# A change to a kernel

A Trainium2 kernel in raw Bass. Each change is traced through the code before it is run; then its result is given, and at the end why.

## The inputs

From the reference program:

~~~python
D_MODEL = 1024
BATCH = 1
SEQ = 1024
DEPTH = 1
DEC_BATCH = 8
DEC_SEQ = 4
PAST_LEN = 4096
PAGE_SIZE = 128
A_HEADS = 8
A_KDIM = 128
A_VDIM = D_MODEL // A_HEADS
A_KW = A_HEADS * A_KDIM
A_VW = A_HEADS * A_VDIM
A_CHUNK = 64
B_QHEADS = 16
B_KVHEADS = 2
B_HDIM = 64
B_GROUP = B_QHEADS // B_KVHEADS
B_QW = B_QHEADS * B_HDIM
B_KVW = B_KVHEADS * B_HDIM
WINDOW = 128
EPS = 1e-6
NEG = -1e30
SPLITS = (A_KW, A_KW, A_VW, A_VW, B_QW, B_KVW, B_KVW, B_QW, D_MODEL, D_MODEL)
IN_COLS = A_KW + A_KW + A_VW + A_VW + B_QW + B_KVW + B_KVW + B_QW + D_MODEL + D_MODEL
kernel_name = "hgrn2_swa_sink_gated_hybrid_step"
_drawn_inputs = setup_inputs
def setup_inputs(seed: int = 0) -> dict:
    key = jax.random.key(seed)
    ks = jax.random.split(key, 16)
    L = min(WINDOW, PAST_LEN)
    f32 = jnp.float32
    return {
        "x_prompt": jax.random.normal(ks[0], (BATCH, SEQ, D_MODEL), f32),
        "x_sample": jax.random.normal(ks[1], (DEC_BATCH, DEC_SEQ, D_MODEL), f32),
        "state_hgrn": 0.5 * jax.random.normal(ks[2], (DEPTH, DEC_BATCH, A_HEADS, A_KDIM, A_VDIM), f32),
        "cache_k": jax.random.normal(ks[3], (DEPTH, DEC_BATCH, L, B_KVHEADS, B_HDIM), f32),
        "cache_v": jax.random.normal(ks[4], (DEPTH, DEC_BATCH, L, B_KVHEADS, B_HDIM), f32),
        "norm_in": 1.0 + 0.02 * jax.random.normal(ks[5], (DEPTH, D_MODEL), f32),
        "w_in": jax.random.normal(ks[6], (DEPTH, D_MODEL, IN_COLS), f32) * D_MODEL ** -0.5,
        "lb_logits": 0.5 * jax.random.normal(ks[7], (DEPTH + 1, A_KW), f32),
        "a_gnorm": 1.0 + 0.02 * jax.random.normal(ks[8], (DEPTH, A_VDIM), f32),
        "b_sinks": 0.5 * jax.random.normal(ks[9], (DEPTH, B_QHEADS), f32),
        "w_pa": jax.random.normal(ks[10], (DEPTH, A_VW, D_MODEL), f32) * A_VW ** -0.5,
        "w_pb": jax.random.normal(ks[11], (DEPTH, B_QW, D_MODEL), f32) * B_QW ** -0.5,
        "w_out": jax.random.normal(ks[12], (DEPTH, D_MODEL, D_MODEL), f32) * D_MODEL ** -0.5,
        "norm_final": 1.0 + 0.02 * jax.random.normal(ks[13], (D_MODEL,), f32),
    }
def setup_inputs(seed=0):
    import zlib
    import numpy as np
    out = dict(_drawn_inputs(seed))
    spreads = {}
    factors = {'a_gnorm': 22.662, 'b_sinks': 200.0, 'norm_final': 20.54, 'w_pb': 4.859}
    for name, (base, spread) in spreads.items():
        noise = np.random.default_rng([zlib.crc32(name.encode()), seed]).standard_normal(out[name].shape)
        drawn = base * np.exp(spread * noise) if base else spread * noise
        out[name] = __import__('jax').numpy.asarray(drawn.astype(out[name].dtype))
    for name, factor in factors.items():
        out[name] = (out[name] * factor).astype(out[name].dtype)
    return out
~~~

## The kernel

This version passes the check below. Parts that the changes do not touch are left out, as marked.

~~~python
from contextlib import ExitStack
import concourse.bass as bass
from concourse import mybir
F32 = mybir.dt.float32
F32R = mybir.dt.float32r
I32 = mybir.dt.int32
ALU = mybir.AluOpType
ACT = mybir.ActivationFunctionType
P = 128
D = 1024
KT = D // P
SEQ = 1024
NB, DEC = 8, 4
NS = NB * DEC
T = SEQ + NS
NC = SEQ // P
SLOTS = 3
W = T // SLOTS
HEADS = 8
QH, HD = 16, 64
EPS = 1e-6
QU = 4
OFFSET = -1e33
CLAMP = 85.0
OFF = dict(q=0, f=1024, i=2048, z=3072, qb=4096, kb=5120, vb=5248, zb=5376, ga=6400, gb=7424)
class Steps:
    def __init__(self, order):
        self.base, self.names, self.now, total = {}, {}, {}, 0
        for phase, names, rounds, skip in order:
            assert len(set(names)) == len(names), phase
            self.base[phase], self.names[phase], self.now[phase] = total - skip, names, skip
            total += len(names) * rounds - skip
    def at(self, where, step):
        phase, i = where
        return i * len(self.names[phase]) + (self.base[phase] + self.names[phase].index(step) + 1)
    def tick(self, where, step):
        phase = where[0]
        want = self.names[phase][self.now[phase] % len(self.names[phase])]
        assert want == step, f"{phase}: {step} stands where {want} is due"
        self.now[phase] += 1
        return 1
class Blocks:
    def __init__(self, first, per, i):
        self.first, self.per, self.i = first, per, i
    def __call__(self, k):
        return (self.i * self.per + (self.first + k), (self.first + k) % 2,
                self.i * (self.per // 2) + (self.first + k) // 2)
def hybrid_step(nc, x_prompt, x_sample, state_hgrn, cache_k, cache_v, norm_in, w_in, lb_logits, a_gnorm,
# ... lines 49 to 65 left out
    act = Steps([
# ... lines 67 to 74 left out
        ("swa_l", exps + [f"pt{n}" for n in range(0, NC, 2)], 1, 0),
        ("swa_s", ["g0", "g1", "g2", "ct0", "es0_0", "es1_0"] + [f"p{u}" for u in range(4)] + ["pt", "g3", "g4", "g5"], 1, 0),
        ("gb", [f"g{n}" for n in range(6)], HEADS // 2 - 1, 0),
        ("split_b", tiles8("h"), 1, 0),
        ("split_m", tiles8("h"), 1, 0),
# ... lines 80 to 121 left out
    with ctx:
        def sb(name, shape, dt=F32, where=ctx):
            return where.enter_context(nc.sbuf_tensor(name, shape, dt))
        def sem(name):
            return ctx.enter_context(nc.semaphore(name))
        pj = [ctx.enter_context(nc.psum_tensor(f"pj{g}", [P, 512], F32)) for g in range(SLOTS)]
        ps_a, ps_b, ps_c, ps_d, ps_e = [ctx.enter_context(nc.psum_tensor(f"ps_{n}", [P, 512], F32)) for n in "abcde"]
# ... lines 129 to 171 left out
        S = sb("S", [P, NC, P], where=area)
        s0 = sb("s0", [P, NB, P], where=area)
        v_exp = sb("v_exp", [P, NB, P], where=area)
        E = sb("E", [P, NC + NB], where=area)
# ... lines 176 to 188 left out
        swa = ExitStack()
        zb = sb("zb", [P, T], where=swa)
        k_out = sb("k_out", [P, 2, P], where=swa)
        dist = sb("dist", [P, 2 * P], where=swa)
        bias = sb("bias", [P, 2, 2 * P], where=swa)
# ... lines 194 to 196 left out
        PT = sb("PT", [P, 3, 4, P], where=swa)
# ... lines 198 to 237 left out
        act_done, dve_done, pe_done, pool_done = sem("act_done"), sem("dve_done"), sem("pe_done"), sem("pool_done")
# ... lines 239 to 243 left out
        slopes_loaded, caches_loaded, bias_s_loaded = sem("slopes_loaded"), sem("caches_loaded"), sem("bias_s_loaded")
# ... lines 245 to 251 left out
        GA, KV, QZ, GB, PB = 33, 49, 50, 66, 74
# ... lines 253 to 270 left out
        block = ctx.enter_context(nc.Block())
        @block.sync
        def _(sp):
            def load(B, src, col):
                n, p, _ = B
                if not (isinstance(n, int) and n < 2):
                    sp.wait_ge(w_lo_ready, n - 1)
                for r in range(2):
                    sp.dma_start(w_raw[p][:, 4 * r:4 * r + 4, :], src[:, 4 * r:4 * r + 4, bass.ds(col, P)]).then_inc(w_loaded[p], 16)
            def token_rows(prompt, sample, t):
                return prompt[0, t * P:(t + 1) * P, :] if t < NC else sample.rearrange("b t d -> (b t) d")
            def load_tokens(t):
                sp.dma_start(x_t[t][0:tile_rows(t), :], token_rows(x_prompt, x_sample, t)).then_inc(x_loaded[t], 16)
            pro = Blocks(0, 1, 0)
            load_tokens(0)
            sp.dma_start(ident[:], c_ident).then_inc(consts_loaded, 16)
            sp.dma_start(rows[0:16, :], lb_logits.rearrange("l (h p) -> (l h) p", p=P)).then_inc(consts_loaded, 16)
            sp.dma_start(rows[16:17, :], a_gnorm).then_inc(consts_loaded, 16)
            sp.dma_start(g_row[:], norm_in.to_broadcast([P, D])).then_inc(g_loaded, 16)
            load_tokens(1)
            load(pro(0), w_in_v, OFF["f"])
            for t in range(2, NC + 1):
                load_tokens(t)
            load(pro(1), w_in_v, OFF["q"])
            load(pro(2), w_in_v, OFF["z"])
            sp.wait_ge(pe_done, pe.at(("pro", 0), f"xb{NC}"))
            sp.dma_start(causal[:], c_causal).then_inc(masks_loaded, 16)
            sp.dma_start(causal_s[:], c_causal_s).then_inc(masks_loaded, 16)
            sp.dma_start(batch_m[:], c_batch).then_inc(masks_loaded, 16)
            def head(i):
                B = head_blocks(i)
                now = now_of(i)
                if is_first(i):
                    sp.dma_start(s0[:], st_in[:, :, 0, :]).then_inc(s0_loaded, 16)
                load(B(0), w_in_v, i * P + OFF["i"])
                if is_last(i):
                    load(B(1), w_in_v, OFF["kb"])
                    load(B(2), w_in_v, OFF["ga"])
                    load(B(3), w_pa_v, 0)
                    load(B(4), w_in_v, OFF["ga"] + P)
                else:
                    load(B(1), w_in_v, i * P + (OFF["f"] + P))
                    load(B(2), w_in_v, i * P + (OFF["q"] + P))
                    load(B(3), w_in_v, i * P + (OFF["z"] + P))
                sp.wait_ge(dve_done, dve.at(now, "s8"))
                sp.dma_start(sp_out[:, bass.ds(i, 1), :], S[:, NC - 1:NC, :]).then_inc(sp_stored, 16)
                sp.wait_ge(dve_done, dve.at(now, "so1"))
                sp.dma_start(st_out[:, :, bass.ds(i, 1), :], s0[:].rearrange("p b (o v) -> p b o v", o=1)).then_inc(s0_stored, 16)
                if not is_last(i):
                    sp.wait_ge(s0_stored, i * 16 + 16)
                    sp.dma_start(s0[:].rearrange("p b (o v) -> p b o v", o=1), st_in[:, :, bass.ds(i + 1, 1), :]).then_inc(s0_loaded, 16)
            head(0)
            with nc.sync.Fori(1, HEADS - 1) as i:
                head(i)
            head(HEADS - 1)
            with nc.sync.Fori(1, HEADS - 1) as j:
                B = Blocks(GA, 2, j)
                load(B(1), w_pa_v, j * P)
                load(B(2), w_in_v, j * P + (OFF["ga"] + P))
            load(Blocks(GA, 2, HEADS - 1)(1), w_pa_v, (HEADS - 1) * P)
            load(Blocks(KV, 1, 0)(0), w_in_v, OFF["vb"])
            def load_pair(B, off, m):
                n, p, _ = B
                sp.wait_ge(w_lo_ready, n - 1)
                for r in range(2):
                    sp.dma_start(w_raw[p][:, :, r * HD:(r + 1) * HD],
                                 w_in_v[:, :, bass.ds(m * HD + (off + r * QH // 2 * HD), HD)]).then_inc(w_loaded[p], 16)
            qz = Blocks(QZ, 2, 0)
            load_pair(qz(0), OFF["qb"], 0)
            load_pair(qz(1), OFF["zb"], 0)
            sp.wait_ge(slot_done, SLOTS * KV)
            sp.dma_start(dist[:], c_dist).then_inc(slopes_loaded, 16)
            sp.dma_start(slopes[:], c_slopes[:, 0:QH]).then_inc(slopes_loaded, 16)
            sp.dma_start(pick[:], c_slopes[:, QH:QH + 8]).then_inc(slopes_loaded, 16)
            sp.dma_start(sinks[:], b_sinks.to_broadcast([P, QH])).then_inc(slopes_loaded, 16)
            for new, old in ((ck_sample, cache_k), (cv_sample, cache_v)):
                sp.dma_start(new[0, :, 0:P - DEC].rearrange("b t h d -> b (t h d)"),
                             old[0, :, DEC:P].rearrange("b t h d -> b (t h d)")).then_inc(caches_stored, 16)
            sp.wait_ge(act_done, act.at(("kv", 0), "ks"))
            sp.wait_ge(dve_done, dve.at(("kv", 0), "vt1"))
            sp.dma_start(ck_prompt[0, 0].rearrange("t h d -> t (h d)"), k_out[:, 0, :]).then_inc(caches_stored, 16)
            sp.dma_start(cv_prompt[0, 0].rearrange("t h d -> t (h d)"), v_tk[:, NC - 1, :]).then_inc(caches_stored, 16)
            for m in range(NB):
                rows_m = slice(DEC * m, DEC * (m + 1))
                sp.dma_start(ck_sample[0, m, P - DEC:P].rearrange("t h d -> t (h d)"), k_out[rows_m, 1, :]).then_inc(caches_stored, 16)
                sp.dma_start(cv_sample[0, m, P - DEC:P].rearrange("t h d -> t (h d)"), v_tk[rows_m, NC, :]).then_inc(caches_stored, 16)
            with nc.sync.Fori(0, HEADS - 1) as m:
                B = Blocks(QZ, 2, m)
                load_pair(B(2), OFF["qb"], m + 1)
                load_pair(B(3), OFF["zb"], m + 1)
            gb = Blocks(GB, 2, 0)
            load(gb(0), w_in_v, OFF["gb"])
            load(gb(1), w_in_v, OFF["gb"] + P)
            sp.wait_ge(pe_done, pe.at(("swa_l", 0), "t7"))
            sp.wait_ge(dve_done, dve.at(("swa_l", 0), "n15"))
            sp.dma_start(ck[:], cache_k[0].rearrange("b t h d -> t b (h d)")).then_inc(caches_loaded, 16)
            sp.dma_start(cv[:], cache_v[0].rearrange("b t h d -> t b (h d)")).then_inc(caches_loaded, 16)
            sp.dma_start(bias_s, c_bias_s).then_inc(bias_s_loaded, 16)
            def load_pb(B, col):
                n, p, _ = B
                sp.wait_ge(w_lo_ready, n - 1)
                for r in range(2):
                    sp.dma_start(w_raw[p][r * HD:(r + 1) * HD, :, :], w_pb_v[r, :, :, bass.ds(col, P)]).then_inc(w_loaded[p], 16)
            with nc.sync.Fori(0, 3) as j:
                B = Blocks(GB, 2, j)
                load(B(2), w_in_v, j * (2 * P) + (OFF["gb"] + 2 * P))
                load(B(3), w_in_v, j * (2 * P) + (OFF["gb"] + 3 * P))
            pb = Blocks(PB, 2, 0)
            load_pb(pb(0), 0)
            load_pb(pb(1), P)
            wo_chunks = [0, 1, 4, 2, 5, 3, 6, 7]
            def load_wo(n):
                if n == 0:
                    sp.wait_ge(dve_done, dve.at(("swa_s", 0), "h"))
                else:
                    sp.wait_ge(wo_lo_ready, n)
                sp.dma_start(wo_raw[:], w_out_v[:, :, bass.ds(wo_chunks[n] * P, P)]).then_inc(wo_loaded, 16)
            load_wo(0)
            for j in range(3):
                load_pb(Blocks(PB, 2, j)(2), (2 * j + 2) * P)
                load_pb(Blocks(PB, 2, j)(3), (2 * j + 3) * P)
                load_wo(2 * j + 1)
                load_wo(2 * j + 2)
            load_wo(7)
            sp.wait_ge(dve_done, dve.at(("split_m", 0), "l7"))
            sp.dma_start(g_fin[:], norm_final.rearrange("(o d) -> o d", o=1).to_broadcast([P, D])).then_inc(g_fin_loaded, 16)
            def load_x(t):
                r = P if t < NC else NS
                sp.dma_start(x_o[t % 3][0:r, :], token_rows(x_prompt, x_sample, t)).then_inc(xo_loaded[t % 3], 16)
            for t in range(3):
                load_x(t)
            for t in range(NC + 1):
                r = P if t < NC else NS
                sp.wait_ge(dve_done, dve.at(("out", 0), f"yn{t}"))
                sp.dma_start(token_rows(y_prompt, y_sample, t), y_o[t % 3][0:r, :]).then_inc(y_stored[t % 3], 16)
                if t + 3 < NC + 1:
                    load_x(t + 3)
            for n in range(3):
                sp.wait_ge(y_stored[n], 16 * 3)
            sp.wait_ge(sp_stored, 16 * HEADS)
            sp.wait_ge(s0_stored, 16 * HEADS)
            sp.wait_ge(caches_stored, 16 * (4 + 2 * NB))
        @block.gpsimd
        def _(g):
            def split_lo(B):
                n, p, _ = B
                g.wait_ge(w_hi_ready, n + 1)
                g.tensor_tensor(w_l[p][:], w_raw[p][:], w_h[p][:].bitcast(F32), ALU.subtract).then_inc(w_lo_ready, 1)
            pro = Blocks(0, 1, 0)
            g.memset(eps[:], EPS).then_inc(pool_done, pool.tick(("pro", 0), "eps"))
            for n in range(3):
                split_lo(pro(n))
            def head(i):
                B, now = head_blocks(i), now_of(i)
# ... lines 425 to 439 left out
            head(0)
            with nc.gpsimd.Fori(1, HEADS - 1) as i:
                head(i)
            head(HEADS - 1)
            with nc.gpsimd.Fori(1, HEADS) as j:
                B = Blocks(GA, 2, j)
# ... lines 446 to 449 left out
            with nc.gpsimd.Fori(0, HEADS - 1) as m:
                B = Blocks(QZ, 2, m)
                split_lo(B(4))
                split_lo(B(5))
            with nc.gpsimd.Fori(0, 4) as j:
                B = Blocks(GB, 2, j)
# ... lines 456 to 458 left out
            def wo_split_lo(n):
                c = wo_chunks[n]
                g.wait_ge(wo_hi_ready, n + 1)
                g.tensor_tensor(wo_at(c, 1), wo_raw[:], wo_at(c, 0).bitcast(F32), ALU.subtract).then_inc(wo_lo_ready, 1)
# ... lines 463 to 470 left out
        def _(a):
            pr = ("pro", 0)
            nc.scalar.preload_act_table_set("natural_log_exp_and_others")
            def split_hi(B):
                n, p, h = B
                a.wait_ge(w_loaded[p], h * 32 + 32)
                if not (isinstance(n, int) and n < 2):
                    a.wait_ge(slot_done, n * 3 - 3)
                a.activation(w_h[p][:], w_raw[p][:], ACT.Copy).then_inc(w_hi_ready, 1)
# ... lines 480 to 503 left out
            def sig(where, name, n_slot, g, out):
                a.wait_ge(slot_done, n_slot)
                a.activation(out[:, span(g)], pj[g][:, 0:W], ACT.Sigmoid).then_inc(act_done, act.tick(where, f"{name}{g}"))
            def copy(where, name, n_slot, g, out, scale=1.0):
                a.wait_ge(slot_done, n_slot)
                a.activation(out[:, span(g)], pj[g][:, 0:W], ACT.Copy, scale=scale).then_inc(act_done, act.tick(where, f"{name}{g}"))
            def log_f(where, i):
                nc.scalar.preload_act_table_set("natural_log_exp_and_others")
                a.wait_ge(act_done, act.at(where, "sf2"))
                a.activation(b[:], k[:], ACT.Ln, scale=oml[:, bass.ds(i, 1)], bias=lb[:, bass.ds(i, 1)]).then_inc(act_done, act.tick(where, "lnf"))
                nc.scalar.preload_act_table(ACT.Sigmoid)
# ... lines 515 to 536 left out
                def v_copy(g):
                    a.wait_ge(slot_done, B(0)[0] * 3 + (g + 1))
                    a.activation(vT[:, span(g)], pj[g][:, 0:W], ACT.Copy).then_inc(act_done, act.tick(now, f"v{g}"))
                def exp(name, need, out, src, scale=1.0):
                    a.wait_ge(dve_done, dve.at(prev, need))
                    a.activation(out, src, ACT.Exp, scale=scale).then_inc(act_done, act.tick(now, name))
# ... lines 543 to 563 left out
                def squares():
                    a.wait_ge(pe_done, pe.at(now, "o0"))
                    a.activation(vT[:, half(0)], ps_e[:], ACT.Square).then_inc(act_done, act.tick(now, "sq0"))
                    a.wait_ge(pe_done, pe.at(now, "o1"))
                    a.activation(vT[:, half(1)], ps_c[:], ACT.Square).then_inc(act_done, act.tick(now, "sq1"))
                    a.wait_ge(pe_done, pe.at(now, "os"))
                    a.activation(vT[:, SEQ:T], ps_d[:, 0:NS], ACT.Square).then_inc(act_done, act.tick(now, "sqs"))
# ... lines 571 to 604 left out
            head(0)
            with nc.scalar.Fori(1, HEADS - 1) as i:
                head(i)
            head(HEADS - 1)
            def split_rows(phase, src, hi):
                for n in range(KT):
                    a.activation(hi[:, n, :], src[:, n, :], ACT.Copy).then_inc(act_done, act.tick((phase, 0), f"h{n}"))
# ... lines 612 to 615 left out
            with nc.scalar.Fori(1, HEADS) as j:
                B = Blocks(GA, 2, j)
# ... lines 618 to 621 left out
                split_hi(B(2))
            qz, here = Blocks(QZ, 2, 0), ("kv", 0)
            split_hi(qz(0))
            a.wait_ge(dve_done, dve.at(("pa", HEADS - 1), "m2"))
            for g in range(SLOTS):
                copy(here, "v", 3 * KV + g + 1, g, zb)
            split_hi(qz(1))
            for g in range(SLOTS):
                copy(here, "q", 3 * QZ + g + 1, g, qT, HD ** -0.5)
# ... lines 631 to 637 left out
            a.activation(k_out[0:NS, 1, :].rearrange("p (h d) -> p h d", h=2), two_heads(ps_e[0:NS, 0:6 * HD]), ACT.Copy).then_inc(act_done, act.tick(here, "ks"))
            split_hi(qz(2))
            for g in range(SLOTS):
                sig(here, "sigz", 3 * (QZ + 1) + g + 1, g, zb)
            split_hi(qz(3))
            def pair(m):
                B, now = Blocks(QZ, 2, m), pair_of(m)
                last = is_last(m)
                nc.scalar.preload_act_table_set("natural_log_exp_and_others")
                for k in quarters:
                    for h in range(2):
                        a.wait_ge(dve_done, dve.at(now, f"nm{h}_{k}"))
                        a.activation(by_head(stat[:, 2, :], k)[:, h, :], by_head(stat[:, 1, :], k)[:, h, :], ACT.Exp,
                                     bias=sink_m[:, h:h + 1]).then_inc(act_done, act.tick(now, f"es{h}_{k}"))
                    for u in range(QU * k, QU * (k + 1)):
                        keys = slice(P if u < 2 else 0, 2 * P)
                        a.activation(scores[:, u, keys], scores[:, u, keys], ACT.Exp, bias=stat[:, 1, u:u + 1],
                                     accum_out=stat[:, 3, u:u + 1]).then_inc(act_done, act.tick(now, f"p{u}"))
                def queries(g):
                    if not last:
                        copy(now, "q", B(2)[0] * 3 + (g + 1), g, qT, HD ** -0.5)
                if not last:
                    a.wait_ge(pe_done, pe.at(now, "s7"))
                    a.wait_ge(dve_done, dve.at(now, "qs"))
                for g in range(2):
                    queries(g)
                for n in range(0, NC, 2):
                    if n == 2:
                        queries(2)
                        if not last:
                            split_hi(B(4))
                    a.wait_ge(pe_done, pe.at(now, f"t{n}"))
                    if n >= 3:
                        a.wait_ge(pe_done, pe.at(now, f"o{n - 3}"))
                    fill = slice(P if n == 0 else 0, 4 * P)
                    src = (ps_a, ps_b, ps_c)[n % 3]
                    a.activation(PT[:, n % 3, :, :].rearrange("p a q -> p (a q)")[:, fill], src[:, fill], ACT.Copy).then_inc(act_done, act.tick(now, f"pt{n}"))
                if not last:
                    nc.scalar.preload_act_table(ACT.Sigmoid)
                    a.wait_ge(dve_done, dve.at(now, "h1"))
                    for g in range(SLOTS):
                        sig(now, "sigz", B(3)[0] * 3 + (g + 1), g, zb)
                    split_hi(B(5))
            with nc.scalar.Fori(0, HEADS - 1) as m:
                pair(m)
            pair(HEADS - 1)
            here = ("swa_s", 0)
            def gate_b(where, step, B, at, g):
                a.wait_ge(slot_done, B[0] * 3 + (g + 1))
                a.activation(sgb[:, at, span(g)], pj[g][:, 0:W].rearrange("p (o t) -> p o t", o=1), ACT.Sigmoid)\
                 .then_inc(act_done, act.tick(where, step))
            gb = Blocks(GB, 2, 0)
            nc.scalar.preload_act_table(ACT.Sigmoid)
            a.wait_ge(dve_done, dve.at(("swa_l", 0), "h1"))
            a.wait_ge(caches_stored, 16 * (4 + 2 * NB))
            for g in range(SLOTS):
                gate_b(here, f"g{g}", gb(0), slice(0, 1), g)
            nc.scalar.preload_act_table_set("natural_log_exp_and_others")
            a.wait_ge(pe_done, pe.at(here, "ct0"))
            a.activation(ckT[:, 0:4, :], ps_a[:].rearrange("p (c v) -> p c v", c=4), ACT.Copy).then_inc(act_done, act.tick(here, "ct0"))
            split_hi(gb(2))
            for h in range(2):
                a.wait_ge(dve_done, dve.at(here, f"nm{h}_0"))
# ... lines 701 to 706 left out
            for g in range(SLOTS):
                gate_b(here, f"g{3 + g}", gb(1), slice(1, 2), g)
            split_hi(gb(3))
            a.wait_ge(dve_done, dve.at(here, "h"))
            with nc.scalar.Fori(1, 4) as j:
                B = Blocks(GB, 2, j)
                for m in range(2):
                    for g in range(SLOTS):
                        gate_b(("gb", j - 1), f"g{3 * m + g}", B(m), bass.ds(j * 2 + m, 1), g)
                    split_hi(B(2 + m))
            a.wait_ge(slot_done, 3 * PB)
            split_rows("split_b", hb, xn_h)
            wo_chunks = [0, 1, 4, 2, 5, 3, 6, 7]
            def wo_split_hi(n):
                a.wait_ge(wo_loaded, 16 * (n + 1))
                a.activation(wo_at(wo_chunks[n], 0), wo_raw[:], ACT.Copy).then_inc(wo_hi_ready, 1)
# ... lines 723 to 748 left out
        def _(t):
            pr = ("pro", 0)
            def slot(B, g, xh=xn_h, xl=xn_l):
                n, p, _ = B
                if g == 0:
                    t.wait_ge(w_hi_ready, n + 1)
                    t.wait_ge(w_lo_ready, n + 1)
                passes = ((w_h[p], xh), (w_h[p], xl), (w_l[p], xh))
                for kt in range(KT):
                    for m, (w, x) in enumerate(passes):
                        mm = nc.tensor.matmul(pj[g][:, 0:W], w[:, kt, :], x[:, kt, span(g)],
                                              start=(kt == 0 and m == 0), stop=(kt == KT - 1 and m == 2))
                mm.then_inc(slot_done, 1)
# ... lines 762 to 777 left out
            for n in range(NC + 1):
# ... lines 779 to 788 left out
                for g in range(SLOTS):
                    done = -(-(g + 1) * W // P) - 1
                    if n == min(done + 1, NC):
                        t.wait_ge(act_done, act.at(pr, f"hi_b{done}"))
                        t.wait_ge(dve_done, dve.at(pr, f"lo_b{done}"))
                        slot(pro(0), g)
            for g in range(SLOTS):
                t.wait_ge(act_done, act.at(pr, f"sf{g}"))
                slot(pro(1), g)
            for g in range(SLOTS):
                t.wait_ge(dve_done, dve.at(pr, f"q{g}"))
                slot(pro(2), g)
            def head(i):
                B, now = head_blocks(i), now_of(i)
                prev = prev_of(i)
                last = is_last(i)
                def turn(bank, at, src, cols, name):
                    for j, c in enumerate(cols):
                        r = P if c < NC else NS
                        mm = nc.tensor.transpose(bank[0:r, at + j * P:at + (j + 1) * P], src[:, c * P:c * P + r], ident[:, :])
                    mm.then_inc(pe_done, pe.tick(now, name))
                for g in range(SLOTS):
                    t.wait_ge(dve_done, dve.at(prev, f"z{g}"))
                    slot(B(0), g)
                t.wait_ge(act_done, act.at(now, "v2"))
                turn(ps_a, 0, vT, range(0, 4), "vt0")
                turn(ps_b, 0, vT, range(4, 8), "vt1")
                turn(ps_e, 0, vT, [NC], "vts")
                def gate_slot(k_block, name, by, g):
                    if last and k_block == 3:
                        return
                    step = f"k{g}b" if last and k_block == 2 else f"{name}{g}"
                    t.wait_ge(by[0], by[1].at(now, step))
                    slot(B(k_block), g)
                gate_slot(1, "v", (act_done, act), 0)
                t.wait_ge(dve_done, dve.at(now, "kD"))
# ... lines 825 to 882 left out
            head(0)
            with nc.tensor.Fori(1, HEADS - 1) as i:
                head(i)
            head(HEADS - 1)
            t.wait_ge(act_done, act.at(("last", 0), "sg2"))
            slots(Blocks(GA, 2, 0)(1), hl_h, hl_l, "split_a")
            with nc.tensor.Fori(1, HEADS) as j:
                B = Blocks(GA, 2, j)
                for g in range(SLOTS):
                    t.wait_ge(dve_done, dve.at(("pa", j - 1), f"m{g}"))
                    slot(B(0), g)
                for g in range(SLOTS):
                    t.wait_ge(act_done, act.at(("pa", j - 1), f"sg{g}"))
                    slot(B(1), g, hl_h, hl_l)
            qz, here = Blocks(QZ, 2, 0), ("kv", 0)
            for g in range(SLOTS):
                t.wait_ge(dve_done, dve.at(("pa", HEADS - 1), f"m{g}"))
                slot(Blocks(KV, 1, 0)(0), g)
            for g in range(SLOTS):
                t.wait_ge(act_done, act.at(here, f"v{g}"))
                slot(qz(0), g)
            for n, bank in enumerate((ps_a, ps_b)):
                for j in range(4):
                    c = 4 * n + j
                    mm = nc.tensor.transpose(bank[:, j * P:(j + 1) * P], zb[:, c * P:(c + 1) * P], ident[:, :])
                mm.then_inc(pe_done, pe.tick(here, f"vt{n}"))
            nc.tensor.transpose(ps_c[0:NS, 0:P], zb[:, SEQ:T], ident[:, :]).then_inc(pe_done, pe.tick(here, "vts"))
            for h in range(2):
                nc.tensor.transpose(ps_d[:, h * P:(h + 1) * P], kT[:, h, SEQ - P:SEQ], ident[:, :])
                mm = nc.tensor.transpose(ps_e[0:NS, h * P:(h + 1) * P], kT[:, h, SEQ:T], ident[:, :])
            mm.then_inc(pe_done, pe.tick(here, "kt"))
            for g in range(SLOTS):
                t.wait_ge(act_done, act.at(here, f"q{g}"))
                slot(qz(1), g)
            def pair(m):
                B, now = Blocks(QZ, 2, m), pair_of(m)
                prev = ("swa", m - 1)
                last = is_last(m)
                z_prev = lambda g: dve.at(prev, f"z{g}")
                t.wait_ge(dve_done, dve.at(prev, "h1"))
                for n in range(NC):
                    if n >= 4:
                        t.wait_ge(dve_done, dve.at(now, f"t{2 * (n - 4) + 1}"))
                    for h in range(2):
                        bank, o = score_bank(n, h)
                        lo = P if n == 0 else 0
                        mm = nc.tensor.matmul(bank[:, o + lo:o + 2 * P], qT[:, n * P:(n + 1) * P],
                                              kT[:, h, (n - 1) * P + lo:(n + 1) * P], start=True, stop=True)
                    mm.then_inc(pe_done, pe.tick(now, f"s{n}"))
                nxt = Blocks(GB, 2, 0)(0) if last else B(2)
                def next_slot(g):
                    t.wait_ge(dve_done, z_prev(g))
                    slot(nxt, g)
                for g in range(2):
                    next_slot(g)
                def turn(n):
                    bank = (ps_a, ps_b, ps_c)[n % 3]
                    t.wait_ge(dve_done, dve.at(now, f"n{2 * n + 1}"))
                    if n >= 3:
                        if n % 2:
                            t.wait_ge(act_done, act.at(now, f"pt{n - 3}"))
                        else:
                            t.wait_ge(dve_done, dve.at(now, f"pt{n - 3}"))
                    for h in range(2):
                        for w in range(1 if n == 0 else 0, 2):
                            o = (2 * h + w) * P
                            mm = nc.tensor.transpose(bank[:, o:o + P], scores[:, 2 * n + h, w * P:(w + 1) * P], ident[:, :])
                    mm.then_inc(pe_done, pe.tick(now, f"t{n}"))
                def out(n):
                    bank, o = (ps_d, ps_e)[n // 4], (n % 4) * P
                    if n % 2:
                        t.wait_ge(dve_done, dve.at(now, f"pt{n}"))
                    else:
                        t.wait_ge(act_done, act.at(now, f"pt{n}"))
                    for h in range(2):
                        rows_h = slice(h * HD, (h + 1) * HD)
                        for w in range(1 if n == 0 else 0, 2):
                            mm = nc.tensor.matmul(bank[rows_h, o:o + P], v_tk[:, n - 1 + w, rows_h], PT[:, n % 3, 2 * h + w, :],
                                                  start=(w == 0 or n == 0), stop=(w == 1))
                    mm.then_inc(pe_done, pe.tick(now, f"o{n}"))
                for n in range(3):
                    turn(n)
                next_slot(2)
                for n in range(NC):
                    out(n)
                    if n + 3 < NC:
                        turn(n + 3)
                if not last:
                    for g in range(SLOTS):
                        t.wait_ge(act_done, act.at(now, f"q{g}"))
                        slot(B(3), g)
            t.wait_ge(act_done, act.at(("kv", 0), "ks"))
            t.wait_ge(dve_done, dve.at(("kv", 0), "vt1"))
            with nc.tensor.Fori(0, HEADS - 1) as m:
                pair(m)
            pair(HEADS - 1)
            here, gb = ("swa_s", 0), Blocks(GB, 2, 0)
            t.wait_ge(caches_loaded, 32)
            t.wait_ge(dve_done, dve.at(("swa_l", 0), "h1"))
            for n, bank in enumerate((ps_a, ps_b)):
                for j in range(4):
                    mm = nc.tensor.transpose(bank[:, j * P:(j + 1) * P], ck[:, 4 * n + j, :], ident[:, :])
                mm.then_inc(pe_done, pe.tick(here, f"ct{n}"))
            t.wait_ge(act_done, act.at(here, "g0"))
            slot(gb(1), 0)
            t.wait_ge(act_done, act.at(here, "ct0"))
            t.wait_ge(dve_done, dve.at(here, "ct1"))
            for u in range(4):
                h, grp = u // 2, u % 2
                rows_h = slice(h * HD, (h + 1) * HD)
                bank, o = (ps_c, ps_d)[h], grp * 2 * P
                for j in range(4):
                    m = 4 * grp + j
                    q_m = q_s[rows_h, m, :, :].rearrange("p g t -> p (g t)")
                    nc.tensor.matmul(bank[32 * j:32 * j + 32, o:o + P], q_m, ckT[rows_h, m, :], start=True, stop=True)
                    mm = nc.tensor.matmul(bank[32 * j:32 * j + 32, o + P:o + P + NS], q_m, kT[rows_h, h, SEQ:T], start=True, stop=True)
                mm.then_inc(pe_done, pe.tick(here, f"s{u}"))
            for g in (1, 2):
                t.wait_ge(act_done, act.at(here, f"g{g}"))
                slot(gb(1), g)
            t.wait_ge(dve_done, dve.at(here, "n3"))
            for u in range(4):
                mm = nc.tensor.transpose(ps_a[:, u * P:(u + 1) * P], sc_s[:, u, 0:P], ident[:, :])
            mm.then_inc(pe_done, pe.tick(here, "pt"))
            for u in range(4):
                mm = nc.tensor.transpose(ps_b[0:NS, u * P:(u + 1) * P], sc_s[:, u, P:P + NS], ident[:, :])
            mm.then_inc(pe_done, pe.tick(here, "pn"))
            t.wait_ge(act_done, act.at(here, "pt"))
            t.wait_ge(dve_done, dve.at(here, "pn"))
            for u in range(4):
                h, grp = u // 2, u % 2
                rows_h = slice(h * HD, (h + 1) * HD)
                nc.tensor.matmul(ps_e[rows_h, grp * P:(grp + 1) * P], v_tk[0:NS, NC, rows_h], PT_n[:, u, :], start=True, stop=True)
                for j in range(4):
                    o = grp * P + 32 * j
                    mm = nc.tensor.matmul(ps_e[rows_h, o:o + 32], cv[:, 4 * grp + j, rows_h], PT_s[:, u, 32 * j:32 * j + 32],
                                          start=False, stop=True, skip_group_check=True)
            mm.then_inc(pe_done, pe.tick(here, "o"))
            with nc.tensor.Fori(1, 4) as j:
                B = Blocks(GB, 2, j)
                for m in range(2):
                    for g in range(SLOTS):
                        t.wait_ge(act_done, act.at(("gb", j - 1), f"g{3 * m + g}") - SLOTS)
                        slot(B(m), g)
            t.wait_ge(act_done, act.at(("gb", 2), "g5"))
            slots(Blocks(PB, 2, 0)(0), xn_h, xn_l, "split_b")
            for g in range(SLOTS):
                t.wait_ge(dve_done, dve.at(("pb", 0), f"g{g}"))
                slot(Blocks(PB, 2, 0)(1), g)
            with nc.tensor.Fori(1, 4) as j:
                B = Blocks(PB, 2, j)
                for m in range(2):
                    for g in range(SLOTS):
                        t.wait_ge(dve_done, dve.at(("pb", j), f"g{3 * m + g}") - 2 * SLOTS)
                        slot(B(m), g)
            here = ("out", 0)
            def token_tile(n, m, kt):
                r = tile_rows(n)
                cols = slice(n * P, n * P + r)
                passes = ((xn_h, 0), (xn_h, 1), (xn_l, 0))
                for i, (x, lo) in enumerate(passes):
                    mm = nc.tensor.matmul(bank_of(n, m)[0:r, :], x[:, kt, cols], wo_rhs(m, lo, kt),
                                          start=(kt == 0 and i == 0), stop=(kt == KT - 1 and i == 2))
                if kt == KT - 1:
                    mm.then_inc(pe_done, pe.tick(here, f"{'ab'[m]}{n}"))
            t.wait_ge(wo_lo_ready, 6)
            for kt in range(KT):
                t.wait_ge(dve_done, dve.at(("split_m", 0), f"l{kt}"))
                for n in range(4):
                    token_tile(n, 0, kt)
            t.wait_ge(wo_lo_ready, 8)
            for n in range(4):
# ... lines 1055 to 1062 left out
        def _(v):
# ... lines 1064 to 1110 left out
            def gated(where, name, g, out):
                v.wait_ge(act_done, act.at(where, f"{'sigq' if name == 'q' else 'sigz'}{g}"))
                tt(out[:, span(g)], out[:, span(g)], pj[g][:, 0:W], ALU.mult).then_inc(dve_done, dve.tick(where, f"{name}{g}"))
            def exponents_of(now, i):
                def need(steps, sem_, name):
                    v.wait_ge(sem_, steps.at(now, name))
                def done(name):
                    return dve.tick(now, name)
# ... lines 1119 to 1153 left out
                def need(steps, sem_, name):
                    v.wait_ge(sem_, steps.at(now, name))
                def done(name):
                    return dve.tick(now, name)
# ... lines 1158 to 1179 left out
                    if c % 4 == 0:
                        need(pe, pe_done, f"u{c // 4}")
                    if c == 0:
                        v.tensor_copy(S[:, 0, :], u).then_inc(dve_done, done("s1"))
                        continue
                    need(dve, dve_done, f"s{c}")
                    if c == NC - 1:
                        need(pe, pe_done, "ps")
                    if c == NC - 1 and not is_first(i):
                        v.wait_ge(sp_stored, i * 16)
                    v.scalar_tensor_tensor(out=S[:, c, :], in0=S[:, c - 1, :], scalar=E[:, c:c + 1], in1=u,
                                           op0=ALU.mult, op1=ALU.add).then_inc(dve_done, done(f"s{c + 1}"))
                if is_first(i):
                    v.wait_ge(masks_loaded, 48)
                for n, bank in enumerate((ps_a, ps_b)):
                    v.copy_predicated(att[:, 4 * n:4 * n + 4, :], causal[:].rearrange("p (o t) -> p o t", o=1).to_broadcast([P, 4, P]),
                                      bank[:].rearrange("p (c t) -> p c t", c=4)).then_inc(dve_done, done(f"att{n}"))
                v.copy_predicated(att_s[:], causal_s[:], ps_e[0:NS, 256:256 + NS]).then_inc(dve_done, done("atts"))
                def gate(name, squared, bank, cols, src):
                    need(act, act_done, squared)
                    v.scalar_tensor_tensor(out=ha[:, bass.ds(i, 1), cols], in0=bank[:, src].rearrange("p (o t) -> p o t", o=1), scalar=par[:, 16:17],
                                           in1=zs[:, cols].rearrange("p (o t) -> p o t", o=1), op0=ALU.mult, op1=ALU.mult).then_inc(dve_done, done(name))
                if not last:
                    exponents_of(now, i + 1)
                    gated(now, "q", 0, q)
                gate("gate0", "sq0", ps_e, half(0), slice(0, 512))
                gate("gate1", "sq1", ps_c, half(1), slice(0, 512))
                gate("gates", "sqs", ps_d, slice(SEQ, T), slice(0, NS))
                if not last:
                    gated(now, "q", 1, q)
                need(pool, pool_done, "s0e")
                for n, bank in enumerate((ps_a, ps_b)):
                    need(pe, pe_done, f"us{n}")
                    tt(s0[:, 4 * n:4 * n + 4, :], s0[:, 4 * n:4 * n + 4, :], bank[:].rearrange("p (b v) -> p b v", b=4), ALU.add).then_inc(dve_done, done(f"so{n}"))
                if last:
                    need(act, act_done, "fx")
                    tt(ha[:, i, :], ha[:, i, :], rs[:], ALU.mult).then_inc(dve_done, done("hal"))
                    return
                gated(now, "q", 2, q)
                for g in range(SLOTS):
                    gated(now, "z", g, zs)
            head(0)
            with nc.vector.Fori(1, HEADS - 1) as i:
                head(i)
            head(HEADS - 1)
            def split_rows(phase, src, hi, lo):
                for n in range(KT):
                    v.wait_ge(act_done, act.at((phase, 0), f"h{n}"))
                    tt(lo[:, n, :], src[:, n, :], hi[:, n, :].bitcast(F32), ALU.subtract).then_inc(dve_done, dve.tick((phase, 0), f"l{n}"))
            split_rows("split_a", ha, hl_h, hl_l)
            one = lambda a: a.rearrange("p (o t) -> p o t", o=1)
            def merge_a(B, j):
                gate = ("last", 0) if isinstance(j, int) else ("pa", j - 1)
                for g in range(SLOTS):
                    v.wait_ge(act_done, act.at(gate, f"sg{g}"))
                    v.wait_ge(slot_done, B(1)[0] * 3 + (g + 1))
                    tt(mg[:, bass.ds(j, 1), span(g)], one(sg[:, span(g)]), one(pj[g][:, 0:W]), ALU.mult).then_inc(dve_done, dve.tick(("pa", j), f"m{g}"))
            merge_a(Blocks(GA, 2, 0), 0)
            with nc.vector.Fori(1, HEADS) as j:
                merge_a(Blocks(GA, 2, j), j)
            here = ("kv", 0)
            v.wait_ge(slopes_loaded, 64)
            for h in range(2):
                v.tensor_tensor_reduce(out=bias[:, h, 0:8], in0=sinks[:, 8 * h:8 * h + 8], in1=pick[:], scale=1.0, scalar=0.0,
                                       op0=ALU.mult, op1=ALU.add, accum_out=sinks_s[:, h:h + 1]).then_inc(dve_done, dve.tick(here, f"sel{h}"))
            v.wait_ge(pe_done, pe.at(here, "vt1"))
            v.tensor_copy(v_tk[:, 4:8, :], ps_b[:].rearrange("p (c v) -> p c v", c=4)).then_inc(dve_done, dve.tick(here, "vt1"))
            for g in range(SLOTS):
                gated(here, "z", g, zb)
            def negate(now, k, new, old, sink, scores_next=len(quarters)):
                v.tensor_scalar(new(0), old(0), sink(0), -1.0, ALU.max, ALU.mult).then_inc(dve_done, dve.tick(now, f"nm0_{k}"))
                if scores_next < len(quarters):
                    v.wait_ge(pe_done, pe.at(now, f"s{2 * scores_next + 1}"))
                v.tensor_scalar(new(1), old(1), sink(1), -1.0, ALU.max, ALU.mult).then_inc(dve_done, dve.tick(now, f"nm1_{k}"))
            def normalise(now, k, st, first, last, target, keys):
                v.wait_ge(act_done, act.at(now, f"p{last - 1}"))
                tt(st[:, 3, first:last], st[:, 3, first:last], st[:, 2, first:last], ALU.add).then_inc(dve_done, dve.tick(now, f"dn{k}"))
                v.wait_ge(dve_done, dve.at(now, f"dn{k}"))
                v.reciprocal(st[:, 4, first:last], st[:, 3, first:last]).then_inc(dve_done, dve.tick(now, f"rd{k}"))
                v.wait_ge(dve_done, dve.at(now, f"rd{k}"))
                for u in range(first, last):
                    v.tensor_scalar(target[:, u, keys(u)], target[:, u, keys(u)], st[:, 4, u:u + 1], None, ALU.mult).then_inc(dve_done, dve.tick(now, f"n{u}"))
            def pair(m):
                now = pair_of(m)
                last = is_last(m)
                keys = lambda u: slice(P if u < 2 else 0, 2 * P)
                for h in range(2):
                    v.tensor_scalar(bias[:, h, :], dist[:], slopes[:, bass.ds(m + 8 * h, 1)], None, ALU.mult).then_inc(dve_done, dve.tick(now, f"b{h}"))
                def biased(u):
                    n, h = u // 2, u % 2
                    (bank, o), lo = score_bank(n, h), P if n == 0 else 0
                    v.tensor_tensor_reduce(out=scores[:, u, lo:2 * P], in0=bank[:, o + lo:o + 2 * P], in1=bias[:, h, lo:2 * P],
                                           scale=1.0, scalar=-3e38, op0=ALU.add, op1=ALU.max,
                                           accum_out=stat[:, 0, u:u + 1]).then_inc(dve_done, dve.tick(now, f"t{u}"))
                v.wait_ge(pe_done, pe.at(now, "s1"))
                v.tensor_copy(sink_m[:].rearrange("p (h m) -> p h m", h=2), sinks[:].rearrange("p (h m) -> p h m", h=2)[:, :, bass.ds(m, 1)])\
                 .then_inc(dve_done, dve.tick(now, "sk"))
                v.wait_ge(dve_done, dve.at(now, "b1"))
                v.tensor_copy(q_s[:, :, bass.ds(m, 1), :], qT[:, SEQ:T].rearrange("p (b o t) -> p b o t", b=NB, o=1)).then_inc(dve_done, dve.tick(now, "qs"))
                for k in quarters:
                    for u in range(QU * k, QU * (k + 1)):
                        biased(u)
                    v.wait_ge(dve_done, dve.at(now, f"t{QU * k + QU - 1}"))
                    negate(now, k, lambda h: by_head(stat[:, 1, :], k)[:, h, :], lambda h: by_head(stat[:, 0, :], k)[:, h, :],
                           lambda h: sink_m[:, h:h + 1], scores_next=k + 1)
                v.tensor_copy(z_s[:, bass.ds(m, 1), :], one(zb[:, SEQ:T])).then_inc(dve_done, dve.tick(now, "zs"))
                for k in quarters:
                    normalise(now, k, stat, QU * k, QU * (k + 1), scores, keys)
                for n in range(1, NC, 2):
                    v.wait_ge(pe_done, pe.at(now, f"t{n}"))
                    if n >= 3:
                        v.wait_ge(pe_done, pe.at(now, f"o{n - 3}"))
                    src = (ps_a, ps_b, ps_c)[n % 3]
                    v.tensor_copy(PT[:, n % 3, :, :].rearrange("p a q -> p (a q)"), src[:]).then_inc(dve_done, dve.tick(now, f"pt{n}"))
                for n, bank in enumerate((ps_d, ps_e)):
                    v.wait_ge(pe_done, pe.at(now, f"o{4 * n + 3}"))
                    tt(hb[:, bass.ds(m, 1), half(n)], one(bank[:]), one(zb[:, half(n)]), ALU.mult).then_inc(dve_done, dve.tick(now, f"h{n}"))
                if not last:
                    for g in range(SLOTS):
                        gated(now, "z", g, zb)
            with nc.vector.Fori(0, HEADS - 1) as m:
                pair(m)
            pair(HEADS - 1)
            here = ("swa_s", 0)
            v.wait_ge(pe_done, pe.at(here, "ct1"))
            v.tensor_copy(ckT[:, 4:8, :], ps_b[:].rearrange("p (c v) -> p c v", c=4)).then_inc(dve_done, dve.tick(here, "ct1"))
            v.wait_ge(bias_s_loaded, 16)
            for u in range(4):
                bank, o = (ps_c, ps_d)[u // 2], (u % 2) * 2 * P
                v.wait_ge(pe_done, pe.at(here, f"s{u | 1}"))
                v.tensor_tensor_reduce(out=sc_s[:, u, :], in0=bank[:, o:o + P + NS], in1=bias_s[:, u, :], scale=1.0, scalar=-3e38,
                                       op0=ALU.add, op1=ALU.max, accum_out=stat_s[:, 0, u:u + 1]).then_inc(dve_done, dve.tick(here, f"t{u}"))
            v.wait_ge(dve_done, dve.at(here, "t3"))
            negate(here, 0, lambda h: stat_s[:, 1, 2 * h:2 * h + 2], lambda h: stat_s[:, 0, 2 * h:2 * h + 2], lambda h: sinks_s[:, h:h + 1])
            normalise(here, 0, stat_s, 0, 4, sc_s, lambda u: slice(0, P + NS))
# ... lines 1315 to 1319 left out
            split_rows("split_b", hb, xn_h, xn_l)
            with nc.vector.Fori(0, 4) as j:
                B, now = Blocks(PB, 2, j), ("pb", j)
                for m in range(2):
# ... lines 1324 to 1343 left out
_INS = ["x_prompt", "x_sample", "state_hgrn", "cache_k", "cache_v", "norm_in", "w_in", "lb_logits", "a_gnorm",
        "b_sinks", "w_pa", "w_pb", "w_out", "norm_final"]
_CONSTS = ["c_ident", "c_causal", "c_causal_s", "c_batch", "c_dist", "c_slopes", "c_bias_s"]
_OUTS = [(1, 1024, 1024), (8, 4, 1024), (1, 1, 8, 128, 128), (1, 1, 128, 2, 64), (1, 1, 128, 2, 64),
         (1, 8, 8, 128, 128), (1, 8, 128, 2, 64), (1, 8, 128, 2, 64)]
def shape_constants():
    import numpy as np
    s, t = np.arange(P)[:, None], np.arange(P)[None, :]
    ss, st = np.arange(NS)[:, None], np.arange(NS)[None, :]
    dist = np.arange(P)[:, None] - (np.arange(2 * P)[None, :] - P)
    slopes = np.float32(2.0) ** (np.float32(-8.0) * np.arange(1, QH + 1, dtype=np.float32) / np.float32(QH))
    row = np.arange(P)
# ... lines 1356 to 1371 left out
def kernel(**inputs):
    import numpy as _np
    import concourse.bacc as _bacc
    from concourse import mybir as _mybir
    from concourse.bass_utils import run_bass_kernel_spmd as _run
    nc = _bacc.Bacc("TRN2", target_bir_lowering=False, num_devices=1)
    constants = shape_constants()
    arrays, args = {}, []
    for name, a in [(n, inputs[n]) for n in _INS] + [(n, constants[n]) for n in _CONSTS]:
        a = _np.ascontiguousarray(a)
        arrays[f"in_{name}_dram"] = a
        args.append(nc.dram_tensor(f"in_{name}_dram", a.shape, _mybir.dt.from_np(a.dtype), kind="ExternalInput").ap())
    for i, shape in enumerate(_OUTS):
        args.append(nc.dram_tensor(f"out_{i}_dram", shape, _mybir.dt.float32, kind="ExternalOutput").ap())
# ... lines 1386 to 1389 left out
~~~

## The check

Each version is built for the chip and then run in the instruction-level simulator with its race detector on. The run must end, and the outputs must be finite and agree with the reference within bounds. A version can fail by a data race, a semaphore race, a deadlock, NaN or inf, wrong values, a read of memory that it has not written, or a refusal by the build. The simulator fills memory that was never written with NaN and refuses most reads of bytes that still belong to an earlier tile.

## Change 1, to the kernel above

~~~diff
--- before.py
+++ after.py
@@ -343,6 +343,8 @@
             sp.dma_start(slopes[:], c_slopes[:, 0:QH]).then_inc(slopes_loaded, 16)
             sp.dma_start(pick[:], c_slopes[:, QH:QH + 8]).then_inc(slopes_loaded, 16)
             sp.dma_start(sinks[:], b_sinks.to_broadcast([P, QH])).then_inc(slopes_loaded, 16)
+            load_pair(qz(2), OFF["qb"], 1)
+            load_pair(qz(3), OFF["zb"], 1)
             for new, old in ((ck_sample, cache_k), (cv_sample, cache_v)):
                 sp.dma_start(new[0, :, 0:P - DEC].rearrange("b t h d -> b (t h d)"),
                              old[0, :, DEC:P].rearrange("b t h d -> b (t h d)")).then_inc(caches_stored, 16)
@@ -354,7 +356,7 @@
                 rows_m = slice(DEC * m, DEC * (m + 1))
                 sp.dma_start(ck_sample[0, m, P - DEC:P].rearrange("t h d -> t (h d)"), k_out[rows_m, 1, :]).then_inc(caches_stored, 16)
                 sp.dma_start(cv_sample[0, m, P - DEC:P].rearrange("t h d -> t (h d)"), v_tk[rows_m, NC, :]).then_inc(caches_stored, 16)
-            with nc.sync.Fori(0, HEADS - 1) as m:
+            with nc.sync.Fori(1, HEADS - 1) as m:
                 B = Blocks(QZ, 2, m)
                 load_pair(B(2), OFF["qb"], m + 1)
                 load_pair(B(3), OFF["zb"], m + 1)
@@ -977,14 +979,14 @@
                 pair(m)
             pair(HEADS - 1)
             here, gb = ("swa_s", 0), Blocks(GB, 2, 0)
+            t.wait_ge(act_done, act.at(here, "g0"))
+            slot(gb(1), 0)
             t.wait_ge(caches_loaded, 32)
             t.wait_ge(dve_done, dve.at(("swa_l", 0), "h1"))
             for n, bank in enumerate((ps_a, ps_b)):
                 for j in range(4):
                     mm = nc.tensor.transpose(bank[:, j * P:(j + 1) * P], ck[:, 4 * n + j, :], ident[:, :])
                 mm.then_inc(pe_done, pe.tick(here, f"ct{n}"))
-            t.wait_ge(act_done, act.at(here, "g0"))
-            slot(gb(1), 0)
             t.wait_ge(act_done, act.at(here, "ct0"))
             t.wait_ge(dve_done, dve.at(here, "ct1"))
             for u in range(4):
@@ -1244,6 +1246,7 @@
                                        op0=ALU.mult, op1=ALU.add, accum_out=sinks_s[:, h:h + 1]).then_inc(dve_done, dve.tick(here, f"sel{h}"))
             v.wait_ge(pe_done, pe.at(here, "vt1"))
             v.tensor_copy(v_tk[:, 4:8, :], ps_b[:].rearrange("p (c v) -> p c v", c=4)).then_inc(dve_done, dve.tick(here, "vt1"))
+            v.wait_ge(dve_done, dve.at(here, "sel1"))
             for g in range(SLOTS):
                 gated(here, "z", g, zb)
             def negate(now, k, new, old, sink, scores_next=len(quarters)):
~~~

### Trace

1. The diff, hunk by hunk.
 - Hunk 1, SP: `load_pair(qz(2), ..., 1)` and `load_pair(qz(3), ..., 1)` now stand before the cache copies. They touch `w_raw[0]`, `w_raw[1]`, `w_loaded` and `w_lo_ready`.
 - Hunk 2, SP: the loop becomes `Fori(1, HEADS - 1)`.
 - Hunk 3, PE: the `g0` wait and `slot(gb(1), 0)` move ahead of the `ck` transposes. They touch `pj[0]`, `ps_a`, `ps_b` and `slot_done`.
 - Hunk 4, DVE: a wait on `sel1` is added before the `gated` z steps.

2. Do hunks 1 and 2 together load each block once? With QZ=50, `qz(2)` is n=52, p=0, and `qz(3)` is n=53, p=1. The old trip m=0 gave `B(2)`=52 and `B(3)`=53 with column index m+1=1, which matches the literal 1. The new loop starts at m=1 with 54 and 55; m=3 gives 58 and 59; m=6 gives 64 and 65. Then `gb(0)`=66 and `gb(1)`=67. The sequence has no gap or repeat, and SP issues it in the same block order.

3. Could the early load overwrite `w_raw` still in use? Block 52 waits `w_lo_ready` >= 51, so the lo split of block 50, the previous user of `w_raw[0]`, has finished. That split waits `g.wait_ge(w_hi_ready, n + 1)` = 51, so ACT's read of block 50 has finished too. Block 53 waits for 52, which covers block 51 in `w_raw[1]` the same way. Both readers are ordered before the write.

4. `w_loaded[p]` counts 32 per block. Block 52 has h=26, so ACT waits 26*32+32 = 864. Its increments begin only after block 50 was consumed, and block 50's own wait for 832 was therefore met earlier. No two blocks of one parity are in flight together, so a wait cannot be filled by a later block's increments.

5. SP now stands at `w_lo_ready` >= 52 before the `ks` and `vt1` waits. Does producing count 52 need anything SP issues later? ACT issues `split_hi(qz(0))`, the three v copies, then `split_hi(qz(1))`, which needs `slot_done` >= 51*3-3 = 150, the end of KV block 49. PE runs KV after the `pa` merges, and its weights were loaded earlier. DVE may wait `slopes_loaded` >= 64, but those four DMAs were issued above the moved lines. The printed Pool `split_lo` waits only on `w_hi_ready`. Pool's lines between its GA loop and the QZ loop are partly left out; no printed line makes them need the cache copies. No cycle appears.

6. Do the cache stores still complete their count? They are 2 + 2 + 2*8 = 20 DMAs, 320, equal to `16 * (4 + 2 * NB)`. ACT waits for that after the last pair. SP reaches the stores after step 5, before loop m=1, and ACT's `ks` does not depend on the stores.

7. Hunk 3: can `g0` happen before the `ck` transposes? ACT waits `h1` of `swa_l`, `caches_stored`, and `slot_done` for `gb(0)`; PE issued all three `gb(0)` slots inside `pair(HEADS - 1)` through `next_slot`. ACT's `ct0` wait comes only after g0, g1 and g2, so ACT is not stuck behind the moved transposes.

8. Are the weights for `gb(1)`, n=67, ready? `slot` waits both counts at 68. ACT's `split_hi(B(5))` in pair m=6 is 50+12+5=67, and Pool's `split_lo(B(5))` matches at m=6. SP loads 67 before waiting for `t7`. Nothing here hangs on `caches_loaded`.

9. PSUM: `slot(gb(1), 0)` overwrites `pj[0]`, whose reader is `g0`, still waited on immediately before. The transposes write `ps_a` and `ps_b`; their readers `pt6` (ACT) and `pt7` (DVE) were waited on by `out(6)` and `out(7)`, and `h1` remains in front. `slot` increments only `slot_done`, in the same order of slots, and the `pe` tick order ct0, ct1, s0 is unchanged. The later `ct0` and `ct1` waits still guard `ckT` and the second use of `ps_a` and `ps_b`.

10. Hunk 4: `sel1` is ticked by an earlier DVE instruction in `kv`, so the target can be reached without later work. The extra wait adds ordering for `bias` and `sinks_s` and removes none.

11. Weighing: the riskiest new access is the DMA of block 53 into `w_raw[1]`, closed by `sp.wait_ge(w_lo_ready, n - 1)` at 52. The remaining doubt is the unseen Pool lines. The forecast is a pass.

Verdict before the run: it passes the check (chance of passing: 92 in 100).

### Result

The version passed the check.

## Why change 1 passed

A near version failed with a data race:

~~~text
RaceCondition: Single-core race (core 0)
WRITE(bias) without proper synchronization with prior op WRITE(bias) which is DVE instruction #457, but this WRITE is only synchronized with DVE instructions through #456.
Prior Instruction I-6016 : DVE TENSOR_TENSOR_REDUCE wait:S[slopes_loaded]>=64 out=[dt.float32@bias_set:[[512, 128], [1, 8]], dt.float32@sinks_s_set:[[2, 128], [1, 1]]] in=[dt.float32@sinks_set:[[16, 128], [1, 8]], dt.float32@pick_set:[[8, 128], [1, 8]], 0, 1] isa_opcode=174 verify=True op_name=TENSOR_TENSOR_REDUCE rd1_en=True subdim=0 shape=CustomDveShape.TTSS imm2=0.0 row=1 perf_max=0 stateful=False 
[cut]
~~~

From that version to this one:

~~~diff
--- before.py
+++ after.py
@@ -1247,4 +1247,5 @@
             v.wait_ge(pe_done, pe.at(here, "vt1"))
             v.tensor_copy(v_tk[:, 4:8, :], ps_b[:].rearrange("p (c v) -> p c v", c=4)).then_inc(dve_done, dve.tick(here, "vt1"))
+            v.wait_ge(dve_done, dve.at(here, "sel1"))
             for g in range(SLOTS):
                 gated(here, "z", g, zb)
~~~

The easiest place to break is `bias`. Both `tensor_tensor_reduce` steps, `sel0` and `sel1`, use it as scratch output, and `pair` rewrites it as `b0` and `b1`.

In the kernel before the change these writes were ordered indirectly. SP waited `dve.at(("kv", 0), "vt1")`, and only then loaded `qz(2)`. ACT's `split_hi(qz(2))` waits on that load and stands before the `sigz` activations, for which DVE waits in `gated`. Hunk 1 of change 1 puts the `qz(2)` load ahead of SP's `vt1` wait, so `sigz` no longer implies that the reductions finished.

The added `v.wait_ge(dve_done, dve.at(here, "sel1"))` restores the order directly. The near version differs only by this line and fails on prior instruction #457, whose wait `S[slopes_loaded]>=64` and 8-wide `bias` output fit `sel0`. The later write is cut from the message; it is likely `b0` in the first `pair`. Being synchronized only through #456 fits ACT's remaining wait on `m2`, likely the DVE step just before `sel0`.

The deciding rule comes from the message: two DVE writes to the same bytes of one buffer need a synchronized order, and DVE program order did not count.

On a chip. No chip run of this version is shown, and a pass in the simulator leaves that open.

The trace in hindsight. Step 10 decided it, but only by half: "adds ordering for `bias` and `sinks_s` and removes none" holds for hunk 4 alone. The trace did not see that hunk 1 takes away the old ordering of `bias` through SP's `vt1` wait, so the wait is needed and not merely harmless. Steps 2 to 6 followed the early loads for buffers, counts and deadlock, not for the order they used to carry. Step 11 named `w_raw[1]` as the riskiest access; the near version's run points to `bias`.

Step 5 left the unprinted Pool lines open; the pass settles that no deadlock arises there in the simulator.

To carry over. When a load moves ahead of a wait on its issuing queue, follow the load's semaphore to every engine it reaches and check which earlier steps, scratch writes included, were ordered only by that chain.
